# A change to a kernel

A Trainium2 kernel in Tile. Each change is traced through the code before it is run; then its result is given, and at the end why.

## The inputs

From the reference program:

~~~python
D_MODEL = 1024
BATCH = 1
SEQ = 1024
DEPTH = 1
PLE_DIM = 256
HEAD_DIM = 64
ATTN_WIDTH = D_MODEL // 2
ATTN_HEADS = ATTN_WIDTH // HEAD_DIM
SSM_WIDTH = D_MODEL - ATTN_WIDTH
SSM_GROUP = 16
SSM_GROUPS = SSM_WIDTH // SSM_GROUP
SSM_STATE = 64
MIX_WIDTH = ATTN_WIDTH + SSM_WIDTH
IN_WIDTH = 4 * ATTN_WIDTH + 2 * SSM_WIDTH
DILATED_CONFIGS = ((128, 1), (512, 4), (2048, 16))
BLOCK_Q = 128
EPS = 1e-6
DT_MIN = 1e-3
DT_MAX = 1e-1
kernel_name = "hymba_s5_longnet_hybrid"
_drawn_inputs = setup_inputs
def setup_inputs(seed: int = 0) -> dict:
    key = jax.random.key(seed)
    ks = jax.random.split(key, 24)
    f32 = jnp.float32
    nrm = lambda k, shape, scale: jax.random.normal(k, shape, f32) * scale
    x = nrm(ks[0], (BATCH, SEQ, D_MODEL), 1.0)
    p = nrm(ks[1], (DEPTH, BATCH, SEQ, PLE_DIM), 1.0)
    mix_norm = 1.0 + nrm(ks[2], (DEPTH, D_MODEL), 0.02)
    w_in = nrm(ks[3], (DEPTH, D_MODEL, IN_WIDTH), D_MODEL ** -0.5)
    q_norm = 1.0 + nrm(ks[4], (DEPTH, HEAD_DIM), 0.02)
    k_norm = 1.0 + nrm(ks[5], (DEPTH, HEAD_DIM), 0.02)
    n_idx = jnp.arange(SSM_STATE, dtype=f32)
    lambda_re = -0.5 + nrm(ks[6], (DEPTH, SSM_GROUPS, SSM_STATE), 0.01)
    lambda_im = math.pi * n_idx + nrm(ks[7], (DEPTH, SSM_GROUPS, SSM_STATE), 0.01)
    log_dt = jax.random.uniform(ks[8], (DEPTH, SSM_GROUPS), f32, math.log(DT_MIN), math.log(DT_MAX))
    b_re = nrm(ks[9], (DEPTH, SSM_GROUPS, SSM_STATE, SSM_GROUP), (2.0 * SSM_GROUP) ** -0.5)
    b_im = nrm(ks[10], (DEPTH, SSM_GROUPS, SSM_STATE, SSM_GROUP), (2.0 * SSM_GROUP) ** -0.5)
    c_re = nrm(ks[11], (DEPTH, SSM_GROUPS, SSM_GROUP, SSM_STATE), (2.0 * SSM_STATE) ** -0.5)
    c_im = nrm(ks[12], (DEPTH, SSM_GROUPS, SSM_GROUP, SSM_STATE), (2.0 * SSM_STATE) ** -0.5)
    d_skip = nrm(ks[13], (DEPTH, SSM_WIDTH), 1.0)
    w_glu = nrm(ks[14], (DEPTH, SSM_WIDTH, SSM_WIDTH), SSM_WIDTH ** -0.5)
    b_glu = nrm(ks[15], (DEPTH, SSM_WIDTH), 0.02)
    w_out = nrm(ks[16], (DEPTH, MIX_WIDTH, D_MODEL), MIX_WIDTH ** -0.5)
    ple_norm = 1.0 + nrm(ks[17], (DEPTH, D_MODEL), 0.02)
    w_ple_gate = nrm(ks[18], (DEPTH, D_MODEL, D_MODEL), D_MODEL ** -0.5)
    w_ple_proj = nrm(ks[19], (DEPTH, PLE_DIM, D_MODEL), PLE_DIM ** -0.5)
    return {"x": x, "p": p, "mix_norm": mix_norm, "w_in": w_in, "q_norm": q_norm,
            "k_norm": k_norm, "lambda_re": lambda_re, "lambda_im": lambda_im, "log_dt": log_dt,
            "b_re": b_re, "b_im": b_im, "c_re": c_re, "c_im": c_im, "d_skip": d_skip,
            "w_glu": w_glu, "b_glu": b_glu, "w_out": w_out, "ple_norm": ple_norm,
            "w_ple_gate": w_ple_gate, "w_ple_proj": w_ple_proj}
def setup_inputs(seed=0):
    import zlib
    import numpy as np
    out = dict(_drawn_inputs(seed))
    spreads = {}
    factors = {'mix_norm': 8.0,
     'q_norm': 8.0,
     'k_norm': 8.0,
     'lambda_re': 64.0,
     'lambda_im': 60.088,
     'log_dt': 60.4,
     'b_re': 64.0,
     'b_im': 64.0,
     'c_re': 64.0,
     'c_im': 64.0,
     'b_glu': 39.639,
     'ple_norm': 64.0,
     'p': 2.9,
     'w_ple_gate': 4.34,
     'w_ple_proj': 2.901}
    for name, (base, spread) in spreads.items():
        noise = np.random.default_rng([zlib.crc32(name.encode()), seed]).standard_normal(out[name].shape)
        drawn = base * np.exp(spread * noise) if base else spread * noise
        out[name] = __import__('jax').numpy.asarray(drawn.astype(out[name].dtype))
    for name, factor in factors.items():
        out[name] = (out[name] * factor).astype(out[name].dtype)
    return out
~~~

## The kernel

This version passes the check below. Parts that the changes do not touch are left out, as marked.

~~~python
import math
from contextlib import ExitStack
import numpy as np
import concourse.bass as bass
import concourse.tile as tile
from concourse import mybir
from concourse._compat import with_exitstack
F32 = mybir.dt.float32
F32R = mybir.dt.float32r
F16 = mybir.dt.float16
I32 = mybir.dt.int32
AF = mybir.ActivationFunctionType
OP = mybir.AluOpType
AX = mybir.AxisListType
BANKS = {"big": 2, "s": 3, "t": 2, "pv": 1}
PSUM = bass.MemoryType.PSUM
DRAM = bass.MemoryType.DRAM
AHEAD = 3000
WARM = 5
XA = 1
MX = "S"
GL = "QV"
GLA = "Q"
UE = "QV"
SB2 = "QQQQQQQV"
GA = 1
GB = ("big", "s", "big", "s")
LASTC = ((0, 512), (512, 768), (768, 1024))
FP = 1000
FRP = 1000
RY = "V"
F7 = "s"
HOLD = (0, 1, 4, 5)
BO = (0, 1, 2, 3, 4, 5, 6, 7)
NA = (0, 1)
YP = (1000, 1000)
SE = "VVVVVQV"
XC = 512
RAW = (3, 2)
LE = ["Q"] * 3 + ["QV"] * 5
HE = ["V"] * 3 + ["AV"] * 5
EY = "QVQVQVQV"
LG = "QV"
LO = {"s": "QV", "a": "QV"}
LP = {"s": 3000, "a": 3000}
EM = "VVVV"
EG = "QQQQ"
EA = "QQ"
ATT = 300
GS = (1, 1, 1, 1, 1, 0, 0, 0)
VS = (1, 1, 1, 1, 1, 1, 1, 1)
VB = ("big", "big", "t", "big", "big", "big", "big", "big")
QB = ("big", "s", "big", "s")
VG = ((0, 1), (2,), (3,), (4,), (5,), (6,), (7,))
OS = (2,) * 8 + (3,) * 8
PB = {"prb": (2, 2), "hl": (2, 2), "pt": (3, 2)}
SB = (2, 1, 1, 1, 4, 4, 4, 6)
P = 128
S = 1024
D = 1024
KT = 8
NB = 8
H = 8
G = 32
EPS = 1e-6
MAGIC = 12582912.0
PI3 = (3.140625, 9.67502593994140625e-4, 1.509957990978376432e-7)
LN2 = (0.693359375, -2.12194440e-4)
EXPC = (1.9875691500e-4, 1.3981999507e-3, 8.3334519073e-3, 4.1665795894e-2, 1.6666665459e-1, 5.0000001201e-1)
SINC = (-2.3818232621796236e-08, 2.752090403416347e-06, -0.00019840767713571623, 0.008333330181173016,
        -0.16666666597353905)
COSC = (1.9899310115715143e-09, -2.7524251492344324e-07, 2.480103449754998e-05, -0.001388888420340662,
        0.04166666648348895, -0.49999999997601074)
MULT = (1, 128, 8, 2, 256, 16, 4, 512, 32, 8, 64)
@with_exitstack
def hybrid_layer(ctx: ExitStack, tc: tile.TileContext, a: dict, dbg=None):
    nc = tc.nc
    V, A, Q = nc.vector, nc.scalar, nc.gpsimd
    class T:
        held = False
        @staticmethod
        def matmul(*args, **kw):
            i = nc.tensor.matmul(*args, **kw)
            if T.held:
                tc.keep_in_program_order(i)
        @staticmethod
        def transpose(*args, **kw):
            i = nc.tensor.transpose(*args, **kw)
            if T.held:
                tc.keep_in_program_order(i)
    E = {"Q": Q, "V": V}
    cp = ctx.enter_context(tc.tile_pool(name="cp", bufs=1))
    ps = ctx.enter_context(tc.tile_pool(name="ps", bufs=2, space=PSUM))
    dr = ctx.enter_context(tc.tile_pool(name="dr", bufs=1, space=DRAM))
    def bank(tag, name, shape=(P, 512)):
        return ps.tile(list(shape), F32, tag=tag, name=name, bufs=BANKS[tag])
    def const(name, shape, src):
        t = cp.tile(list(shape), F32, name=name)
        nc.sync.dma_start(t, src)
        return t
    def bcast_rows(ap, n):
        return ap.unsqueeze(0).to_broadcast([P, n])
    u_s = dr.tile([4, 8, P, P], F32, name="u_s")
    k_s = dr.tile([512, 240], F32, name="k_s")
    sg_s = dr.tile([512, S], F32, name="sg_s")
    sa_s = dr.tile([NB, P, 512], F32, name="sa_s")
    yg_s = dr.tile([512, S], F32, name="yg_s")
    h_s = dr.tile([D, S], F32, name="h_s")
    def mm3(o, lh, ll, rh, rl, first, last):
        T.matmul(o, lh, rh, start=first, stop=False)
        T.matmul(o, lh, rl, start=False, stop=False)
        T.matmul(o, ll, rh, start=False, stop=last)
    def rsqrt(pool, v, shape, tag, steps=3):
        y = pool.tile(list(shape), I32, tag=tag + "y", name=tag + "y")
        t = pool.tile(list(shape), F32, tag=tag + "t", name=tag + "t")
        V.tensor_scalar(y, v.bitcast(I32), 1, None, op0=OP.logical_shift_right)
        V.tensor_scalar(y, y, -1.0, float(0x5F3759DF), op0=OP.mult, op1=OP.add)
        f = y.bitcast(F32)
        for _ in range(steps):
            V.tensor_tensor(t, f, f, op=OP.mult)
            V.scalar_tensor_tensor(t, t, -0.5, v, op0=OP.mult, op1=OP.mult)
            V.scalar_tensor_tensor(f, t, 1.5, f, op0=OP.add, op1=OP.mult)
        return f
    ident = cp.tile([P, P], F32, name="ident")
    wp = ctx.enter_context(tc.tile_pool(name="wp", bufs=4, side="right"))
    rp = ctx.enter_context(tc.tile_pool(name="rp", bufs=2, side="right"))
    ph1 = ExitStack()
    rawp = [ph1.enter_context(tc.tile_pool(name="raw1", bufs=RAW[0], side="right"))]
    xp = ph1.enter_context(tc.tile_pool(name="xp", bufs=1, side="right"))
    mixn = xp.tile([P, KT], F32, name="mixn")
    MQ = {"Q": Q, "A": A, "S": nc.sync}
    ones = cp.tile([P, 1], F32, name="ones")
    warm = cp.tile([P, 1], F32, name="warm")
    with tc.high_priority(offset=2 * AHEAD):
        V.memset(ones, 1.0)
        A.activation(warm, ones, AF.Square)
        MQ[MX].dma_start(mixn, a["mix_norm"])
        wt_ = bank("t", "warm", (P, 256))
        for _ in range(WARM):
            T.matmul(wt_, ones.to_broadcast([P, P]), ones.to_broadcast([P, 256]), start=True, stop=True)
    sp = ExitStack()
    s1 = sp.enter_context(tc.tile_pool(name="s1", bufs=1))
    wbp = sp.enter_context(tc.tile_pool(name="wbp", bufs=2))
    def load_w(pool, src, k, c0, tagp="w", gain=None, nbuf=8, lo="QV", pri=AHEAD):
        with tc.high_priority(offset=pri):
            return load_w_(pool, src, k, c0, tagp, gain, nbuf, lo)
    def load_w_(pool, src, k, c0, tagp, gain, nbuf, lo_on):
        raw = rawp[0].tile([P, 512], F32, tag="wr", name=f"{tagp}r{k}_{c0}")
        nc.sync.dma_start(raw, src[k * P:(k + 1) * P, c0:c0 + 512])
        th, tl = ("pg", "pg") if tagp == "pg" else (tagp + "h", tagp + "l")
        hi = pool.tile([P, 512], F32R, tag=th, name=f"{tagp}h{k}_{c0}", bufs=nbuf)
        lo = pool.tile([P, 512], F32R, tag=tl, name=f"{tagp}l{k}_{c0}", bufs=nbuf)
        if gain is None:
            A.activation(hi, raw, AF.Copy)
            E[lo_on[k % len(lo_on)]].tensor_tensor(lo, raw, hi.bitcast(F32), op=OP.subtract)
        else:
            A.activation(hi, raw, AF.Copy, scale=gain)
            V.scalar_tensor_tensor(lo, raw, gain, hi.bitcast(F32), op0=OP.mult, op1=OP.subtract)
        return hi, lo
    xps = [ph1.enter_context(tc.tile_pool(name=f"x{k}", bufs=1, side="right")) for k in range(KT)]
    xh = [xps[k].tile([P, S], F32R, name=f"xh{k}") for k in range(KT)]
    xl = [xps[k].tile([P, S], F32R, name=f"xl{k}") for k in range(KT)]
    rrp = ExitStack()
    rr = rrp.enter_context(tc.tile_pool(name="rr", bufs=1, side="right"))
    rrow = rr.tile([P, S], F32, name="rrow")
    xrp = ExitStack()
    xq = xrp.enter_context(tc.tile_pool(name="xq", bufs=1, side="right"))
    ss = xq.tile([P, S], F32, name="ss")
    col = cp.tile([P, 3 * NB], F32, name="col")
    rcol, rsq_, vcol = col[:, 0:NB], col[:, NB:2 * NB], col[:, 2 * NB:3 * NB]
    def stats_cols(ss, name, out_col):
        t = bank("t", name + "c", (P, NB))
        for b in range(NB):
            T.matmul(t[:, b:b + 1], ss[:, b * P:(b + 1) * P], ones, start=True, stop=True)
        V.tensor_scalar(vcol, t, 1.0 / D, EPS, op0=OP.mult, op1=OP.add)
        r = rsqrt(cp, vcol, [P, NB], "rs")
        V.tensor_copy(out_col, r)
    def stats_rows(name, out_col, out_row):
        for n in range(2):
            m = bank("t", f"{name}r{n}")
            for b in range(4):
                T.matmul(m[:, b * P:(b + 1) * P], out_col[:, 4 * n + b:4 * n + b + 1].to_broadcast([P, P]),
                         ident, start=True, stop=True)
            V.tensor_copy(out_row[:, n * 512:(n + 1) * 512], m)
    wu = []
    acc = [bank(("big", "big", "s", "s", "s", "pv")[j], f"u{j}") for j in range(6)]
    for k in range(KT):
        xr = xq.tile([P, S], F32, tag="xr", name=f"xr{k}", bufs=4)
        with tc.high_priority(offset=AHEAD):
            nc.sync.dma_start(xr[:, 0:XC], a["x"][k * P:(k + 1) * P, 0:XC])
        wu.append(load_w(wp, a["w_in"], k, 2048))
        if XC < S:
            with tc.high_priority(offset=AHEAD):
                nc.sync.dma_start(xr[:, XC:], a["x"][k * P:(k + 1) * P, XC:])
        if k == 0:
            nc.sync.dma_start(ident, a["ident"])
        for n in range(2):
            c = slice(n * 512, (n + 1) * 512)
            with tc.high_priority(offset=AHEAD if k < XA else 0):
                A.activation(xh[k][:, c], xr[:, c], AF.Copy, scale=mixn[:, k:k + 1])
                V.scalar_tensor_tensor(xl[k][:, c], xr[:, c], mixn[:, k:k + 1], xh[k].bitcast(F32)[:, c],
                                       op0=OP.mult, op1=OP.subtract)
        for j in range(6):
            f, n = divmod(j, 2)
            c = slice(n * 512, (n + 1) * 512)
            mm3(acc[j], wu[k][0][:, f * P:(f + 1) * P], wu[k][1][:, f * P:(f + 1) * P],
                xh[k][:, c], xl[k][:, c], k == 0, k == KT - 1)
        if k == 0:
            A.activation(ss, xr, AF.Square)
        else:
            A.activation(xr, xr, AF.Square)
            (Q if k % 2 else V).tensor_tensor(ss, ss, xr, op=OP.add)
    uraw = [xq.tile([P, S], F32, tag="xr", name=f"uraw{f}", bufs=4) for f in range(4)]
    with tc.high_priority(offset=AHEAD):
        for j in range(6):
            A.activation(uraw[j // 2][:, (j % 2) * 512:(j % 2 + 1) * 512], acc[j], AF.Copy)
    acc = [bank("big", f"u{j}") for j in (6, 7)]
    for k in range(KT):
        for n in range(2):
            mm3(acc[n], wu[k][0][:, 3 * P:], wu[k][1][:, 3 * P:], xh[k][:, n * 512:(n + 1) * 512],
                xl[k][:, n * 512:(n + 1) * 512], k == 0, k == KT - 1)
    with tc.high_priority(offset=AHEAD):
        for n in range(2):
            A.activation(uraw[3][:, n * 512:(n + 1) * 512], acc[n], AF.Copy)
    with tc.high_priority(offset=AHEAD):
        stats_cols(ss, "st1", rcol)
        V.tensor_tensor(rsq_, rcol, rcol, op=OP.mult)
    def feat_tile(w, f, n, tag, name):
        o = bank(tag, name)
        c = slice(n * 512, (n + 1) * 512)
        for k in range(KT):
            mm3(o, w[k][0][:, f * P:(f + 1) * P], w[k][1][:, f * P:(f + 1) * P],
                xh[k][:, c], xl[k][:, c], k == 0, k == KT - 1)
        return o
    def ev(name, shape=(P, 512)):
        return rp.tile(list(shape), F32, tag="ev", name=name, bufs=4)
    def wa(name, shape, dt=F32):
        return rp.tile(list(shape), dt, tag="wa", name=name, bufs=2)
    def wb(name, shape, dt=F32):
        return wbp.tile(list(shape), dt, tag="wb", name=name, bufs=2)
    def tok_tiles(w, bs, names, tag):
        os_ = [bank(tag, name) for name in names]
        for k in range(KT):
            for o, b in zip(os_, bs):
                c = slice(b * P, (b + 1) * P)
                mm3(o, xh[k][:, c], xl[k][:, c], w[k][0], w[k][1], k == 0, k == KT - 1)
        return os_
    def gates():
        w = [load_w(wp, a["w_in"], k, 1536, lo=GLA) for k in range(KT)]
        for bs in ((0, 1), (2,), (3,), (4,), (5,), (6,), (7,)):
            for b, o in zip(bs, tok_tiles(w, bs, [f"ga{b}" for b in bs], "big")):
                gt_ = ev(f"gate_a{b}")
# ... lines 253 to 269 left out
    def gate_out():
        gt_, f, n = gated.pop(0)
        A.activation(gt_, gt_, AF.Silu)
        A.dma_start(sg_s[f * P:(f + 1) * P, n * 512:(n + 1) * 512], gt_)
    gates_ = gates()
    def fill(n=1):
        for _ in range(n):
            next(gates_, None)
    T.held = True
    fill()
    stats_rows("st1", rcol, rrow)
    def p16(name):
        return s1.tile([P, G, 16], F32, tag="p16", name=name, bufs=9)
    def par(name, shape, src):
        t = p16(name) if len(shape) == 3 else s1.tile(list(shape), F32, name=name)
        for hf in range(2):
            nc.sync.dma_start(t[hf * 64:(hf + 1) * 64], src)
        return t
    lre = par("lre", [P, G], a["lambda_re"])
    lim = par("lim", [P, G], a["lambda_im"])
    ldt = s1.tile([P, G], F32, name="ldt")
# ... lines 291 to 295 left out
    dsk = s1.tile([P, 4], F32, name="dsk")
    nc.sync.dma_start(dsk, a["d_skip"])
    eye16 = s1.tile([P, 16], F32, name="eye16")
    nc.sync.dma_start(eye16, a["eye16"])
    sgn = s1.tile([P, 1], F32, name="sgn")
    V.memset(sgn[0:64], 1.0)
    V.memset(sgn[64:128], -1.0)
    mvec = s1.tile([P, 11], F32, name="mvec")
    for i_, m in enumerate(MULT):
        Q.memset(mvec[:, i_:i_ + 1], float(m))
    pa, pb = (s1.tile([P, 34, G], F32, name=n) for n in ("pa", "pb"))
# ... lines 307 to 314 left out
    def tmp(shape=(P, G), dt=F32, tag=None, bufs=12):
        cnt[0] += 1
        return s1.tile(list(shape), dt, tag=tag or "tmp", name=f"tmp{cnt[0]}", bufs=bufs)
    def named(n, shape=(P, G)):
        return s1.tile(list(shape), F32, name=n)
    def tt(o, x, y, op):
        V.tensor_tensor(o, x, y, op=op)
        return o
    def ts(o, x, s, op, s2_=None, op2=None):
        if op2 is None:
            V.tensor_scalar(o, x, s, None, op0=op)
        else:
            V.tensor_scalar(o, x, s, s2_, op0=op, op1=op2)
        return o
    def stt(o, x, s, y, op, op2):
        V.scalar_tensor_tensor(o, x, s, y, op0=op, op1=op2)
        return o
    def exp_exact(o, x):
        live = ts(tmp(), x, -87.3, OP.is_ge)
# ... lines 334 to 353 left out
    def half_turns(k, x):
        ts(k, x, 1.0 / math.pi, OP.mult, MAGIC, OP.add)
        return ts(k, k, MAGIC, OP.subtract)
    def reduced(o, k, x):
        for c in PI3:
            x = stt(o, k, -c, x, OP.mult, OP.add)
        return o
    kf = half_turns(tmp(), th)
    r = reduced(tmp(), kf, th)
    def wide(n):
        return p16(n).rearrange("p g c -> p (g c)")[:, 0:11 * G].rearrange("p (m g) -> p m g", m=11)
# ... lines 365 to 387 left out
    are, aim = mcs[:, 0], msn[:, 0]
# ... lines 389 to 404 left out
    def bc(x, n):
        return x.unsqueeze(2).to_broadcast([P, G, n])
    ba, bb = p16("ba"), p16("bb")
    w16 = p16("w16")
    Q.tensor_tensor(ba, bre, bc(scr, 16), op=OP.mult)
    tt(w16, bim, bc(sci, 16), OP.mult)
    tt(ba, ba, w16, OP.subtract)
    Q.tensor_tensor(bb, bim, bc(scr, 16), op=OP.mult)
    tt(w16, bre, bc(sci, 16), OP.mult)
    tt(bb, bb, w16, OP.add)
    def turned(xa, xb, ya, yb, i, n, shape):
        mre, mim = (x[:, i:i + n].unsqueeze(2).to_broadcast(shape) for x in (mcs, msn))
        w = [p16(f"pw{i}{j}").rearrange("p g c -> p (g c)")[:, 0:n * shape[2] * G].rearrange(
            "p (s m g) -> p s m g", s=n, g=G) for j in range(2)]
        tt(ya, xa, mre, OP.mult)
        tt(w[0], xb, mim, OP.mult)
        tt(ya, ya, w[0], OP.add)
        tt(yb, xb, mre, OP.mult)
        tt(w[1], xa, mim, OP.mult)
        tt(yb, yb, w[1], OP.subtract)
    def sets(x):
        return x[:, 0:27].rearrange("p (s i) g -> p s i g", s=3)
    va, vb = sets(pa), sets(pb)
    for j, m in enumerate((1, 2, 4)):
        turned(va[:, :, 0:m], vb[:, :, 0:m], va[:, :, m:2 * m], vb[:, :, m:2 * m], 3 * j, 3, [P, 3, m, G])
    turned(*(x[:, a_:a_ + 8].unsqueeze(1) for a_ in (18, 26) for x in (pa, pb)), 10, 1, [P, 1, 8, G])
    ts(pa[0:64, 8], mcs[0:64, 9], 1.0, OP.mult)
    ts(pa[64:128, 8], msn[64:128, 9], -1.0, OP.mult)
    ts(pb[0:64, 8], msn[0:64, 9], -1.0, OP.mult)
    ts(pb[64:128, 8], mcs[64:128, 9], -1.0, OP.mult)
    def rows(x, i, n, gs):
        return x[:, i:i + n, gs].rearrange("p i g -> p g i")
    fill(3)
    for f in range(4):
        ust = [s1.tile([P, 4, P], F32, tag="ust", name=f"ust{f}{e}", bufs=3) for e in range(2)]
        for n in range(2):
            o = uraw[f][:, n * 512:(n + 1) * 512]
            v5 = "p (b c e h) -> p e c b h"
            ov, rv = (t_.rearrange(v5, b=4, c=4, e=2) for t_ in (o, rrow[:, n * 512:(n + 1) * 512]))
            for e in range(2):
              with tc.high_priority(offset=AHEAD):
                E[UE[e]].tensor_tensor(ust[e][:, :, n * 64:(n + 1) * 64].rearrange("p c (b h) -> p c b h", b=4),
                                ov[:, e], rv[:, e], op=OP.mult)
        for e in range(2):
            nc.sync.dma_start(u_s[f, 4 * e:4 * e + 4].rearrange("j p k -> p j k"), ust[e])
    xrp.close()
    s2 = sp.enter_context(tc.tile_pool(name="s2", bufs=2))
    kz = s1.tile([P, 240], F32, name="kz")
    bmt = [s1.tile([P, 320], F32, name=f"bm{j}") for j in range(2)]
    bm = [t_[:, 0:256].rearrange("p (j x) -> p j x", x=64) for t_ in bmt]
    bmd = [t_.rearrange("p (j x) -> p j x", x=80)[:, :, 0:16] for t_ in bmt]
    Q.memset(kz, 0.0)
    for j in range(2):
        Q.memset(bmt[j], 0.0)
    def q4(name, shape=(P, 4, P), tag="tt", bufs=SB[7]):
        return s2.tile(list(shape), F32, tag=tag, name=name, bufs=bufs)
    def over_l(x, n):
        return x.unsqueeze(3).to_broadcast([P, 4, n, 16])
    def over_c(x, n):
        return x.unsqueeze(2).to_broadcast([P, 4, n, 16])
    def kern_build(i):
        f, h2 = divmod(i, 2)
        gs = slice(4 * i, 4 * i + 4)
        nm = f"_{f}{h2}"
        g = q4("g" + nm, (P, 4, 8, 16), "g", SB[2])
        w = q4("gw" + nm, (P, 4, 9, 16), "cw", SB[3])
        Q.tensor_tensor(g, over_l(rows(pa, 0, 8, gs), 8), over_c(ba[:, gs], 8), op=OP.mult)
        E[SE[0]].tensor_tensor(w[:, :, 0:8], over_l(rows(pb, 0, 8, gs), 8), over_c(bb[:, gs], 8), op=OP.mult)
        E[SE[1]].tensor_tensor(g, g, w[:, :, 0:8], op=OP.add)
        cpw = q4("cp" + nm, (P, 4, 9, 16), "cp", SB[4])
        w = q4("cw" + nm, (P, 4, 9, 16), "cw", SB[3])
        Q.tensor_tensor(cpw, over_l(rows(pa, 0, 9, gs), 9), over_c(cre[:, gs], 9), op=OP.mult)
        E[SE[2]].tensor_tensor(w, over_l(rows(pb, 0, 9, gs), 9), over_c(cim[:, gs], 9), op=OP.mult)
        E[SE[3]].tensor_tensor(cpw, cpw, w, op=OP.add)
        V.tensor_copy(bmd[h2], g[:, :, 0, :])
        return g, cpw
    def kern_pe(i, g, cpw):
        f, h2 = divmod(i, 2)
        nm = f"_{f}{h2}"
        fr = slice(f * P, (f + 1) * P)
        gp = bank("t", "gp" + nm)
        for j in range(4):
            T.transpose(gp[:, j * P:(j + 1) * P], g[:, j].rearrange("p l c -> p (l c)"), ident)
        gt = [q4(f"gt{ri}" + nm, (P, 4, P), "gt", SB[5]) for ri in range(2)]
        for ri in range(2):
            A.activation(gt[ri].rearrange("p g (u s) -> p g u s", u=2),
                         gp.rearrange("p (g s) -> p g s", g=4)[:, :, 64 * ri:64 * ri + 64].unsqueeze(2)
                         .to_broadcast([P, 4, 2, 64]), AF.Copy)
        if not h2:
            kps[f] = bank("pv", f"kp{f}")
        kp = kps[f]
        for j in range(4):
            T.matmul(kp[64 * h2:64 * h2 + 64, 0:P], bm[h2][:, j, :],
                     cpw[:, j, 0:8, :].rearrange("p l c -> p (l c)"), start=j == 0, stop=j == 3)
        if h2:
            stt(kz[:, 112:128], eye16, dsk[:, f:f + 1], kp[:, 0:16], OP.mult, OP.add)
            A.activation(kz[:, 128:240], kp[:, 16:P], AF.Copy)
            nc.sync.dma_start(k_s[fr], kz)
            wts[f] = s2.tile([P, 8, P], F32, tag="wt", name=f"wt{f}", bufs=SB[1])
            for jr in range(8):
                nc.sync.dma_start(wts[f][16 * jr:16 * jr + 16],
                                  k_s[fr, 16 * jr:16 * jr + P].rearrange("(g c) f -> c g f", c=16))
        return gt
    def ssm_inputs(f):
        ut = s2.tile([P, 8, P], F32, tag="ut", name=f"ut{f}", bufs=SB[0])
        nc.sync.dma_start(ut.rearrange("p g k -> p (g k)"), u_s[f].rearrange("j (c g) k -> (j c) (g k)", g=8))
        return ut
    def table(i):
        gs = slice(4 * i, 4 * i + 4)
        nm = f"_{i // 2}{i % 2}"
        tc_, tf = q4("tc" + nm, tag="e", bufs=SB[6]), q4("tf" + nm, tag="e", bufs=SB[6])
        def hi_(x):
            return rows(x, 9, 8, gs).unsqueeze(3).to_broadcast([P, 4, 8, 16])
        def lo_(x):
            return rows(x, 18, 16, gs).unsqueeze(2).to_broadcast([P, 4, 8, 16])
        def v4(x):
            return x.rearrange("p g (a b) -> p g a b", b=16)
        w = q4("ew" + nm)
        Q.tensor_tensor(v4(tc_), hi_(pa), lo_(pa), op=OP.mult)
        E[SE[4]].tensor_tensor(v4(w), hi_(pb), lo_(pb), op=OP.mult)
        E[SE[5]].tensor_tensor(tc_, tc_, w, op=OP.subtract)
        A.activation(tf[0:64], tc_[64:128], AF.Copy, scale=-1.0)
        A.activation(tf[64:128], tc_[0:64], AF.Copy)
        return tc_, tf
    def scan_pe(i, gt, ut):
        nm = f"_{i // 2}{i % 2}"
        uth = ut[:, 4 * (i % 2):4 * (i % 2) + 4]
        vp = [bank("s", f"vp{ri}" + nm) for ri in range(2)]
        for ri in range(2):
            for j in range(4):
                T.matmul(vp[ri][:, j * P:(j + 1) * P], gt[ri][:, j, :], uth[:, j, :], start=True, stop=True)
        return [x.rearrange("p (g k) -> p g k", g=4) for x in vp]
    def ssm_scan(i, vp3, tc_, tf, cpw):
        g0, nm = 4 * i, f"_{i // 2}{i % 2}"
        w, w2 = q4("w" + nm), q4("wf" + nm)
        tt(w, vp3[0], tc_, OP.mult)
        tt(w2, vp3[1], tf, OP.mult)
        E[SE[6]].tensor_tensor(w, w, w2, op=OP.add)
        y = q4("y" + nm)
        for j in range(4):
            V.tensor_tensor_scan(y[:, j, :], r8[:, g0 + j:g0 + j + 1].to_broadcast([P, P]), w[:, j, :], 0.0,
                                 op0=OP.mult, op1=OP.add)
        n = P - 1
        xs = []
        for t_, eng in ((tc_, V), (tf, V)):
            x = q4(f"xpv{len(xs)}" + nm)
            Q.memset(x[:, :, 0], 0.0)
            eng.tensor_tensor(x[:, :, 1:], y[:, :, 0:n], t_[:, :, 0:n], op=OP.mult)
            xs.append(x)
        return xs
    def ssm_cp(i, cpw):
        cpi = q4(f"cpi_{i // 2}{i % 2}", (P, 4, 8, 16), "cpi", 2)
        for hf in range(2):
            A.activation(cpi[64 * hf:64 * hf + 64], cpw[64:128, :, 1:9], AF.Copy)
        A.activation(cpw[64:128, :, 1:9], cpw[0:64, :, 1:9], AF.Copy)
        return cpi
    def ssm_out(f, h2, xpv, ygt, cpw, ut, wt):
        nm = f"_{f}{h2}"
        uth, wth = ut[:, 4 * h2:4 * h2 + 4], wt[:, 4 * h2:4 * h2 + 4]
        yp = bank("s", "yp" + nm)
        for j in range(4):
            o = yp[:, j * P:(j + 1) * P]
            T.matmul(o, uth[:, j, :], wth[:, j, :], start=True, stop=False)
            T.matmul(o, xpv[0][:, j, :], cpw[:, j, 1:9, :].rearrange("p l c -> p (l c)"), start=False, stop=False)
            T.matmul(o, xpv[1][:, j, :], xpv[2][:, j].rearrange("p l c -> p (l c)"), start=False, stop=True)
        for e in range(2):
            A.activation(ygt[e][:, :, 4 * h2:4 * h2 + 4, :].rearrange("p i g c -> p g i c"),
                         yp.rearrange("p (g i c) -> p g i c", g=4, i=8)[:, :, 4 * e:4 * e + 4], AF.Gelu)
    def ssm_store(f, ygt):
        fr = slice(f * P, (f + 1) * P)
        for e in range(2):
            yt = bank("t", f"yt{f}{e}")
            for c in range(4):
                T.transpose(yt[:, c * P:(c + 1) * P],
                            ygt[1 - e][:, 3 - c].rearrange("p g c -> p (g c)"), ident)
            yo = wb(f"yo{f}{e}", (P, 8, 4, 16))
            A.activation(yo.rearrange("p b c h -> p c b h"),
                         yt.rearrange("p (c b h) -> p c b h", c=4, b=8), AF.Copy)
            nc.sync.dma_start(
                yg_s[fr].rearrange("p (b c e h) -> p b c e h", b=8, c=4, e=2)[:, :, :, e, :], yo)
    kps, wts, ygt, xpv = {}, {}, {}, {}
    gcp = {i: kern_build(i) for i in range(2)}
    tabs = {0: table(0)}
    inp = {0: ssm_inputs(0)}
    fill(2)
    gt = {0: kern_pe(0, *gcp[0])}
    fill()
    gt[1] = kern_pe(1, *gcp[1])
    for i in range(9):
        if i:
            xpv[i - 1].append(ssm_cp(i - 1, gcp[i - 1][1]))
        if i < 8:
            f = i // 2
            if i % 2 == 0 and f < 3:
                inp[f + 1] = ssm_inputs(f + 1)
            vp3 = scan_pe(i, gt[i], inp[f])
        fill()
        if i < 8:
            xpv[i] = ssm_scan(i, vp3, *tabs[i], gcp[i][1])
        if i + 2 < 8:
            gcp[i + 2] = kern_build(i + 2)
        if i + 1 < 8:
            tabs[i + 1] = table(i + 1)
        if i:
            f, h2 = divmod(i - 1, 2)
            if not h2:
                ygt[f] = [wa(f"ygt{f}{e}", (P, 4, 8, 16)) for e in range(2)]
            ssm_out(f, h2, xpv[i - 1], ygt[f], gcp[i - 1][1], inp[f], wts[f])
        if i < 1:
            fill()
        if i + 2 < 8:
            gt[i + 2] = kern_pe(i + 2, *gcp[i + 2])
        if i % 2 == 1 and i > 1:
            ssm_store(i // 2 - 1, ygt[i // 2 - 1])
    fill(16)
    T.held = False
    ssm_store(3, ygt[3])
    sp.close()
    rrp.close()
    kvp = ExitStack()
    at = kvp.enter_context(tc.tile_pool(name="at", bufs=1))
    ph2 = ExitStack()
    b2 = ph2.enter_context(tc.tile_pool(name="b2", bufs=2))
    b3, turn = [], {}
    def b2t(tag, name, shape, bufs, dt=F32):
        return b2.tile(list(shape), dt, tag=tag, name=name, bufs=bufs)
    def buf(tag, name, shape, dt=F32):
        turn[tag] = turn.get(tag, 0) + 1
        i = b3 and turn[tag] % sum(PB[tag]) >= PB[tag][0]
        return b3[0].tile(list(shape), dt, tag=tag, name=name, bufs=PB[tag][1]) if i else \
            b2t(tag, name, shape, PB[tag][0], dt)
    def halves(name):
        return buf("hl", name, (P, 10, P), F16)
    qh, ql, ks = (at.tile([P, H, S], F16, name=n) for n in ("qh", "ql", "ks"))
    gv = b2t("prb", "gv", (P, 64), PB["prb"][0])
    vc = at.tile([P, 4, H, 2, 64], F16, name="vc")
    gq, gk = ev("gq", (P, 64)), ev("gk", (P, 64))
    nc.sync.dma_start(gq, bcast_rows(a["q_norm"], 64))
    nc.sync.dma_start(gk, bcast_rows(a["k_norm"], 64))
    gc = cp.tile([P, 4], F32, name="gc")
    gm, lm, igm = gc[:, 0:1], gc[:, 1:2], gc[:, 2:3]
    stt(gv, gq, -0.125, gk, OP.mult, OP.mult)
    V.tensor_reduce(gm, gv, axis=AX.X, op=OP.max)
    V.tensor_reduce(lm, gv, axis=AX.X, op=OP.min)
    stt(gm, lm, -1.0, gm, OP.mult, OP.max)
    ts(gm, gm, 1.0, OP.max)
    V.reciprocal(igm, gm)
    ts(gv, gv, igm, OP.mult)
    mask = const("mask", [P, 4 * P + 7 * 32], a["mask"])
    ts(mask, mask, igm, OP.mult, -1.0, OP.mult)
    def per_head(x):
        return x.unsqueeze(2).to_broadcast([P, 8, 64])
    for which, c0 in (("q", 0), ("k", 512)):
        w = [load_w(wp, a["w_in"], k, c0) for k in range(KT)]
        for bp in range(4):
            ms = rp.tile([P, 2, 8], F32, tag="ms", name=f"ms{which}{bp}")
            raws = []
            pair = (2 * bp, 2 * bp + 1)
            for b, o in zip(pair, tok_tiles(w, pair, [f"{which}{b}" for b in pair], QB[bp])):
                o = o.rearrange("p (h d) -> p h d", d=64)
                raw, sq = ev(f"raw{which}{b}", (P, 8, 64)), wa(f"sq{which}{b}", (P, 8, 64))
                with tc.high_priority(offset=100):
                    A.activation(sq, o, AF.Square)
                    if which == "q":
                        V.tensor_tensor(raw, o, gv.unsqueeze(1).to_broadcast([P, 8, 64]), op=OP.mult)
                    else:
                        A.activation(raw, o, AF.Copy)
                V.tensor_reduce(ms[:, b % 2], sq, axis=AX.X, op=OP.add)
                raws.append(raw)
            bs = slice(2 * bp, 2 * bp + 2)
            tt(ms, ms, rsq_[:, bs].unsqueeze(2).to_broadcast([P, 2, 8]), OP.mult)
            ts(ms, ms, 1.0 / 64, OP.mult, EPS, OP.add)
            rs = rsqrt(rp, ms, [P, 2, 8], "qs")
            tt(rs, rs, rcol[:, bs].unsqueeze(2).to_broadcast([P, 2, 8]), OP.mult)
            for b in (2 * bp, 2 * bp + 1):
                raw, c = raws[b % 2], slice(b * P, (b + 1) * P)
                Q.tensor_tensor(raw, raw, per_head(rs[:, b % 2]), op=OP.mult)
                if which == "q":
                    both = raw.unsqueeze(2).to_broadcast([P, 8, 2, 64])
                    hi, lo = (halves(f"{which}{n}{b}")[:, 0:8] for n in "hl")
                    hv, lv = (t_.rearrange("p h (u d) -> p h u d", u=2) for t_ in (hi, lo))
                    A.activation(hv, both, AF.Copy)
                    tt(lv, both, hv, OP.subtract)
                    nc.sync.dma_start(qh[:, :, c], hi, transpose=True)
                    nc.sync.dma_start(ql[:, :, c], lo, transpose=True)
                else:
                    hl = halves(f"{which}{b}")[:, 0:8]
                    A.activation(hl[:, :, 0:64], raw, AF.Copy)
                    tt(hl[:, :, 64:128], raw, hl[:, :, 0:64], OP.subtract)
                    nc.sync.dma_start(ks[:, :, c], hl, transpose=True)
    ma, ms_ = {}, {}
    def split(hi, lo, src, eng=Q):
        A.activation(hi, src, AF.Copy)
        eng.tensor_tensor(lo, src, hi.bitcast(F32), op=OP.subtract)
    def mdense(b, n):
        return mask[:, (3 - b) * P:(3 - b + n) * P]
    def mfar(b):
        return mask[:, 4 * P + (7 - b) * 32:4 * P + (7 - b) * 32 + P]
    dense_kb = {0: (0, 1), 1: (0, 2), 2: (0, 3), 3: (0, 4), 4: (3, 5), 5: (4, 6), 6: (4, 7), 7: (4, 8)}
    def far_scores(far, b, hd):
        for qq, st_ in ((qh, True), (ql, False)):
            for c in range(4):
                T.matmul(far[32 * c:32 * c + 32], qq[:, hd, b * P + 32 * c:b * P + 32 * c + 32],
                         ks[:, hd, 0:512].rearrange("p (b q) -> p b q", q=P)[:, :, 32 * c:32 * c + 32],
                         start=st_, stop=not st_, tile_position=(0, 32 * c))
    def attention():
        held = []
        def output(b):
            n, at_ = b // 4, atok.pop(b)
            tp = bank("t", f"at{b}").rearrange("p (r t) -> p r t", t=P)
            for j in range(4):
                T.transpose(tp[:, j], at_[:, j], ident)
            if n not in ma:
                ma[n] = quad(f"mah{n}"), quad(f"mal{n}")
            split(*(t_[:, b % 4] for t_ in ma[n]), tp.rearrange("p r t -> p (r t)"), V)
        atok, gates_of = {}, {}
        for i_, b in enumerate(BO):
# ... lines 722 to 726 left out
            pv = bank("pv", f"pv{b}").rearrange("p (h d) -> p h d", d=64)
            first = True
            def row_min(hd, out, sc, msk, init, acc_):
                V.tensor_tensor_reduce(out, sc, msk, gm, init, op0=OP.add, op1=OP.min, accum_out=acc_[:, hd:hd + 1])
            gates_of[b] = b2t("ga", f"ga{b}", (P, 8, 64), GA)
            nc.sync.dma_start(gates_of[b].rearrange("p h d -> p (h d)"), sa_s[b])
            for h0 in range(0, H, m):
                pr_ = buf("prb", f"p{b}{h0}", (P, 5, P))
                sc = bank("s", f"sc{b}{h0}")
                if b == 7 and h0 % 4 == 0:
                    far7 = bank(F7, f"far{b}{h0}")
                    for j in range(4):
                        far_scores(far7[:, j * P:(j + 1) * P], b, h0 + j)
                elif nf and b < 7:
                    far_scores(sc[:, n * P:nt * P], b, h0)
                for i in range(m):
                    for qq, st_ in ((qh, True), (ql, False)):
                        T.matmul(sc[:, i * n * P:(i + 1) * n * P], qq[:, h0 + i, b * P:(b + 1) * P],
                                 ks[:, h0 + i, k0 * P:k1 * P], start=st_, stop=not st_)
                if nf:
                    far = far7[:, h0 % 4 * P:(h0 % 4 + 1) * P] if b == 7 else sc[:, n * P:nt * P]
# ... lines 748 to 756 left out
                if HE[b][h0 % len(HE[b])] == "A":
                    A.activation(hl[:, 0:na], pr_[:, 0:na], AF.Copy)
                else:
                    V.tensor_copy(hl[:, 0:na], pr_[:, 0:na])
                E[LE[b][h0 % len(LE[b])]].tensor_tensor(hl[:, na:2 * na], pr_[:, 0:na], hl[:, 0:na], op=OP.subtract)
                pt = buf("pt", f"pt{b}{h0}", (P, 10, P), F16)
                nc.sync.dma_start(pt[:, 0:2 * na], hl[:, 0:2 * na], transpose=True)
                for i in range(m):
                    hd = h0 + i
                    end = hd == H - 1
                    for j in range(n):
                        for lp, lv in ((0, 0), (0, 1), (1, 0)):
                            T.matmul(pv[:, hd], pt[:, nf + i * nt + j + na * lp, :], vv[:, k0 + j, hd, lv, :],
                                     start=first, stop=end and not nf and j == n - 1 and lp == 1)
                            first = False
                    if nf:
                        for lp, lv in ((0, 0), (0, 1), (1, 0)):
                            for c in range(4):
                                T.matmul(pv[32 * c:32 * c + 32, hd], pt[:, na * lp, 32 * c:32 * c + 32],
                                         vc[:, c, hd, lv, :], start=False, stop=end and lp == 1,
                                         tile_position=(0, 32 * c))
                if h0 + m < H:
                    yield
            if i_ not in HOLD:
                for b_ in list(atok):
                    output(b_)
# ... lines 783 to 787 left out
            tt(atok[b].rearrange("p r (h d) -> p (r h) d", d=64), pv, gl, OP.mult)
            if i_ not in HOLD:
                output(b)
            yield
    att = attention()
    def step(n):
        for _ in range(n):
            with tc.high_priority(offset=ATT):
                next(att, None)
    vv = at.tile([P, NB, H, 2, 64], F16, name="vv")
    sc_ = cp.tile([P, 12 + NB], F32, name="vscale")
# ... lines 799 to 803 left out
    with tc.high_priority(offset=AHEAD):
        V.tensor_reduce(sc_[:, 10:11], fro, axis=AX.X, op=OP.add)
        fp = bank("t", "fp", (P, 1))
        T.matmul(fp, ones.to_broadcast([P, P]), sc_[:, 10:11], start=True, stop=True)
        V.tensor_copy(sc_[:, 11:12], fp)
        sr = rsqrt(cp, sc_[:, 11:12], [P, 1], "rs", 0)
# ... lines 810 to 812 left out
    for g in VG:
      for b, o in zip(g, tok_tiles(w, g, [f"v{b}" for b in g], VB[g[0]])):
# ... lines 815 to 818 left out
        with tc.high_priority(offset=AHEAD):
            o3 = o.rearrange("p (h d) -> p h d", d=64)
            A.activation(vv[:, b, :, 0, :], o3, AF.Copy, scale=rv[:, b:b + 1])
            stt(vv[:, b, :, 1, :], o3, rv[:, b:b + 1], vv[:, b, :, 0, :], OP.mult, OP.subtract)
        step(VS[b])
    ph1.close()
    rawp[0] = ctx.enter_context(tc.tile_pool(name="raw2", bufs=RAW[1], side="right"))
    mpx = ExitStack()
    mp = mpx.enter_context(tc.tile_pool(name="mp", bufs=6, side="right"))
    b3.append(ph2.enter_context(tc.tile_pool(name="b3", bufs=2, side="right")))
    def quad(name):
        return mp.tile([P, 4, 512], F32R, tag="mx", name=name, bufs=6)
    def ld(name):
        return ev(name)
    bg = cp.tile([P, 4], F32, name="bg")
# ... lines 834 to 890 left out
    def spill(f, n, c, xr):
        nc.sync.dma_start(h_s[f * P:(f + 1) * P, c], xr)
# ... lines 893 to 896 left out
    hp = ctx.enter_context(tc.tile_pool(name="hp", bufs=1))
    ssb = hp.tile([P, S], F32, name="ssb")
    plen = hp.tile([P, KT], F32, name="plen")
    nc.sync.dma_start(plen, a["ple_norm"])
    hh_ = [hp.tile([P, S], F32R, name=f"hh{k}") for k in range(KT)]
    hl_ = [hp.tile([P, S], F32R, name=f"hl{k}") for k in range(KT)]
    def finish(f, n, c, xr):
        A.activation(hh_[f][:, c], xr, AF.Copy)
        tt(hl_[f][:, c], xr, hh_[f].bitcast(F32)[:, c], OP.subtract)
        if f == 0:
            A.activation(ssb[:, c], xr, AF.Square)
        else:
            A.activation(xr, xr, AF.Square)
            E[SB2[f]].tensor_tensor(ssb[:, c], ssb[:, c], xr, op=OP.add)
    out_proj("a", h_s, 1.0, finish)
    rrow = hp.tile([P, S], F32, name="rrow2")
    mpx.close()
    ep = ctx.enter_context(tc.tile_pool(name="ep", bufs=24, side="right"))
    def page(name, dt=F32R):
        return ep.tile([P, 512], dt, tag="pg", name=name, bufs=24)
# ... lines 917 to 925 left out
    for sec in range(2):
        w = [load_w(wp, a["w_ple_gate"], k, sec * 512, gain=plen[:, k:k + 1]) for k in range(KT)]
        wq = [load_w(ep, a["w_ple_proj"], k, sec * 512, "pg", nbuf=24) for k in range(2)]
        for fi in range(4):
            f = sec * 4 + fi
            fs = slice(fi * P, (fi + 1) * P)
            last = f == 7
            def proj():
                for n in range(2):
                    es.append(bank("t", f"pe{f}{n}"))
                    for k in range(2):
                        mm3(es[n], wq[k][0][:, fs], wq[k][1][:, fs], *pp[k, n], k == 0, k == 1)
            def gate(os_, cs):
                for k in range(KT):
                    for o, c in zip(os_, cs):
                        mm3(o[:, 0:c.stop - c.start], w[k][0][:, fs], w[k][1][:, fs], hh_[k][:, c], hl_[k][:, c],
                            k == 0, k == KT - 1)
            def store(o, c):
                n, d, m = c.start // 512, slice(c.start % 512, (c.stop - 1) % 512 + 1), c.stop - c.start
                hs, gt_ = (page(f"{x}{f}{c.start}", F32)[:, 0:m] for x in ("hs", "gg"))
                Q.tensor_tensor(hs, hh_[f].bitcast(F32)[:, c], hl_[f].bitcast(F32)[:, c], op=OP.add)
                tt(gt_, o[:, 0:m], rrow[:, c], OP.mult)
                A.activation(gt_, gt_, AF.Sigmoid)
                tt(gt_, es[n][:, d], gt_, OP.mult)
                (V if last else Q).tensor_tensor(gt_, gt_, hs, op=OP.add)
                nc.sync.dma_start(a["out"][f * P:(f + 1) * P, c], gt_)
            es = []
            if last:
                proj()
                for c in LASTC:
# ... lines 956 to 965 left out
def _tokens(x):
    f = x.shape[1]
    y = np.asarray(x).reshape(8, 16, 2, 4, f)[:, :, ::-1, ::-1, :]
    return np.ascontiguousarray(y.transpose(4, 0, 3, 2, 1).reshape(f, S))
def _untokens(y):
    f = y.shape[0]
    x = np.asarray(y).reshape(f, 8, 4, 2, 16).transpose(1, 4, 3, 2, 0)[:, :, ::-1, ::-1, :]
    return np.ascontiguousarray(x.reshape(S, f))
def _w_in_columns():
    n = np.arange(3072)
    n[2048:2560] = n[2048:2560].reshape(4, 8, 16).transpose(0, 2, 1).reshape(512)
    return n
def _mask():
# ... lines 979 to 982 left out
    def lnn(dl):
        n = ((dl >= 0) & (dl <= 128)).astype(int) + ((dl >= 0) & (dl % 4 == 0) & (dl <= 512)) \
            + ((dl >= 0) & (dl % 16 == 0) & (dl <= 2048))
        return np.where(n > 0, np.log(np.maximum(n, 1)), neg).astype(np.float32)
    m = np.zeros((P, 4 * P + 7 * 32), np.float32)
    for i, d in enumerate((3, 2, 1, 0)):
        m[:, i * P:(i + 1) * P] = lnn(off[:, None] + 128 * d - off[None, :])
    s = np.arange(32)
    e2, h2 = 1 - s // 16, s % 16
    for i, d in enumerate((7, 6, 5, 4, 3, 2, 1)):
        k = (8 * h2 + 4 * e2)[None, :] + c[:, None]
        m[:, 4 * P + i * 32:4 * P + (i + 1) * 32] = neg if d == 1 else lnn(off[:, None] + 128 * d - k)
    return m
def _layout(inputs):
    i = {k: np.asarray(v) for k, v in inputs.items()}
    c = np.ascontiguousarray
    def cols(v):
        return c(v.reshape(-1, P).T)
    return {
# ... lines 1002 to 1022 left out
        "eye16": c(np.tile(np.eye(16, dtype=np.float32), (8, 1))),
        "mask": _mask(),
    }
def kernel(**inputs):
    import concourse.bacc as bacc
    from concourse.bass_utils import run_bass_kernel_spmd
    nc = bacc.Bacc("TRN2", target_bir_lowering=False, num_devices=1, dynamic_dma_scratch_size=512)
    arrays, aps = {}, {}
    for name, v in _layout(inputs).items():
        arrays[f"in_{name}"] = v
        aps[name] = nc.dram_tensor(f"in_{name}", v.shape, mybir.dt.from_np(v.dtype), kind="ExternalInput").ap()
    aps["out"] = nc.dram_tensor("out_t", (D, S), F32, kind="ExternalOutput").ap()
    with tile.TileContext(nc, schedule_with_timeline_sim=True) as tc:
        hybrid_layer(tc, aps)
    r = run_bass_kernel_spmd(nc, [arrays], core_ids=[0])
    return _untokens(r.results[0]["out_t"])[None]
~~~

## The check

Each version is built for the chip and then run in the instruction-level simulator with its race detector on. The run must end, and the outputs must be finite and agree with the reference within bounds. A version can fail by a data race, a semaphore race, a deadlock, NaN or inf, wrong values, a read of memory that it has not written, or a refusal by the build. The simulator fills memory that was never written with NaN and refuses most reads of bytes that still belong to an earlier tile. Tile gives a tile its slot at its first write; tiles of one tag take their slots in the order in which the code first writes them, while other ready work may be reordered; a deadlock over slots is found when the kernel is built.

## Change 1, to the kernel above

~~~diff
--- before.py
+++ after.py
@@ -75,7 +75,7 @@
 @with_exitstack
 def hybrid_layer(ctx: ExitStack, tc: tile.TileContext, a: dict, dbg=None):
     nc = tc.nc
-    V, A, Q = nc.vector, nc.scalar, nc.gpsimd
+    V, Q = nc.vector, nc.gpsimd
     class T:
         held = False
         @staticmethod
@@ -89,6 +89,16 @@
             if T.held:
                 tc.keep_in_program_order(i)
     E = {"Q": Q, "V": V}
+    class AH:
+        @staticmethod
+        def activation(*args, **kw):
+            i = nc.scalar.activation(*args, **kw)
+            if AH.held:
+                tc.keep_in_program_order(i)
+            return i
+        held = False
+        dma_start = staticmethod(nc.scalar.dma_start)
+    A = AH
     cp = ctx.enter_context(tc.tile_pool(name="cp", bufs=1))
     ps = ctx.enter_context(tc.tile_pool(name="ps", bufs=2, space=PSUM))
     dr = ctx.enter_context(tc.tile_pool(name="dr", bufs=1, space=DRAM))
@@ -523,9 +533,10 @@
         Q.tensor_tensor(v4(tc_), hi_(pa), lo_(pa), op=OP.mult)
         E[SE[4]].tensor_tensor(v4(w), hi_(pb), lo_(pb), op=OP.mult)
         E[SE[5]].tensor_tensor(tc_, tc_, w, op=OP.subtract)
+        return tc_, tf
+    def table_f(tc_, tf):
         A.activation(tf[0:64], tc_[64:128], AF.Copy, scale=-1.0)
         A.activation(tf[64:128], tc_[0:64], AF.Copy)
-        return tc_, tf
     def scan_pe(i, gt, ut):
         nm = f"_{i // 2}{i % 2}"
         uth = ut[:, 4 * (i % 2):4 * (i % 2) + 4]
@@ -585,9 +596,11 @@
     kps, wts, ygt, xpv = {}, {}, {}, {}
     gcp = {i: kern_build(i) for i in range(2)}
     tabs = {0: table(0)}
+    table_f(*tabs[0])
     inp = {0: ssm_inputs(0)}
     fill(2)
     gt = {0: kern_pe(0, *gcp[0])}
+    AH.held = True
     fill()
     gt[1] = kern_pe(1, *gcp[1])
     for i in range(9):
@@ -614,8 +627,11 @@
             fill()
         if i + 2 < 8:
             gt[i + 2] = kern_pe(i + 2, *gcp[i + 2])
+        if i + 1 < 8:
+            table_f(*tabs[i + 1])
         if i % 2 == 1 and i > 1:
             ssm_store(i // 2 - 1, ygt[i // 2 - 1])
+    AH.held = False
     fill(16)
     T.held = False
     ssm_store(3, ygt[3])
~~~

### Trace

1. The hunks, in order.
 - `V, Q = nc.vector, nc.gpsimd`: `A` loses its binding here.
 - Class `AH`: `activation` wraps `nc.scalar.activation` and calls `tc.keep_in_program_order(i)` while `AH.held`. `dma_start` is passed through, and `A = AH`.
 - `table` returns `tc_, tf` without filling `tf`; the new `table_f` does the two `activation` writes (tag "e", 4 slots).
 - `table_f(*tabs[0])` follows `table(0)`. `AH.held = True` comes after `kern_pe(0)`.
 - In the loop, `table_f(*tabs[i + 1])` comes after `kern_pe(i + 2)` and before `ssm_store`. `AH.held = False` follows the loop.

2. Names. Is any use of `A` left without a method? The printed uses are `A.activation` and `A.dma_start`; both exist. `"A": A` in `MQ` is looked up only with `MX = "S"`. `AH.held` is read inside a method and is set in the class body before any call. Uses in left-out lines are not judged. The first binding of `A` precedes every printed use.

3. Who writes `tf` before it is read? The first read is `tt(w2, vp3[1], tf, OP.mult)` in `ssm_scan(i)`. For i=0, `table_f(*tabs[0])` runs before the loop. For i=1, `table_f` at the end of trip 0 precedes `ssm_scan(1)` in trip 1. For i=7, it is at the end of trip 6. Each write covers partitions 0-63 and 64-127. So `tf` is fully written in time.

4. Tag "e": the first writes come in the order tc0, tf0, tc1, tf1, and so on, as before. In trip i, `tc_` of i+1 needs a third pair's slot; with 4 slots it uses those of i-1, freed by `ssm_scan(i-1)` in trip i-1. That closes on `SB[6]` = 4.

5. What does the hold fix? From `fill()` before `kern_pe(1)` through the loop, the ScalarE activations keep code order among themselves, and TensorE work was already ordered by `T.held`. The order of ScalarE work in trip i is now: `ssm_cp(i-1)`, gate work in `fill()`, the two Gelu writes in `ssm_out(i-1)`, the copies in `kern_pe(i+2)`, the two in `table_f`, then the `yo` copies of `ssm_store`. The question for each slot is whether its release needs an activation later in this order than its next first write.

6. Tags "gt", "cpi", "cp". "gt" has 4 slots: `kern_pe(i+2)` writes two while the pair of i+1 lives, and the pair of i was read by `scan_pe(i)` earlier in the trip. "cpi" has 2 slots: one tile per trip, read in the same trip. "cp" has 4 slots: i-1, i, i+1 and i+2 are live at once, which is exactly 4. None of them makes a ScalarE write wait for a later ScalarE write.

7. Tag "wt", 1 slot. `wts[1]` is written by DMA in `kern_pe(3)` in trip 1, while `wts[0]` is read by `ssm_out` of h2=1 in trip 2. The write is a sync DMA, outside the hold, and can wait. The `kz` copy of `kern_pe(5)` needs the earlier `k_s` DMA to have read `kz`, and that does not depend on "wt". No cycle here.

8. Tag "wa", 2 slots: `wa(f"ygt{f}{e}", ...)` makes two tiles per f, so ygt[0] fills both slots. First writes are the Gelu activations of `ssm_out` with h2=0.
 - Trip 1: `ssm_out(0, 0, ...)` writes ygt[0][0] and ygt[0][1].
 - Trip 2: `ssm_out(0, 1, ...)` writes their other halves. There is no store, since `i % 2 == 1` fails.
 - Trip 3: i-1=2, so f=1, h2=0. `ygt[1]` is made and `ssm_out` issues its Gelu writes. `ssm_store(0, ygt[0])` comes only at the end of this trip.
 So both Gelu writes of trip 3 need slots that `ssm_store(0)` frees through its transposes, later in the code. While activations were free, ScalarE could run later copies in the meantime.

9. Can TensorE reach those transposes with ScalarE stopped at the Gelu? TensorE order in trip 3: `scan_pe(3)`, gate matmuls, the `ssm_out` matmuls into `yp`, `kern_pe(5)`, the `ssm_store(0)` transposes. The matmuls into `yp` do not need ygt[1]. `kern_pe(5)` needs a "t" bank for gp5, and `BANKS["t"]` is 2.
 - gp3 (trip 1) and gp4 (trip 2) are read by `gt` copies of earlier trips, so both banks are free by now.
 - gp5 takes one bank. Its release needs the `A.activation(gt[ri]...)` copies of `kern_pe(5)`, behind both Gelus in the hold.
 - `ssm_store(0)`, e=0: yt00 takes the other bank and reads `ygt[1 - e]`, that is ygt[0][1]. Its release needs the `yo` copy, also behind the Gelus.
 - e=1: yt01 needs a third bank, and it alone reads ygt[0][0].

10. Closing the chain. The yt00 transposes free at most ygt[0][1], so the first Gelu may take that slot. The second Gelu needs the slot of ygt[0][0], freed only after the yt01 transposes. Those need a "t" bank, held by gp5 and yt00. Both banks are released only by activations that the hold puts after the second Gelu. If slots rotate, the first Gelu already stops. The cycle is: Gelu e=1, then yt01, then a "t" bank, then the `gt` or `yo` copy, then Gelu e=1. If the hold is one order across engines, the transposes themselves come after the Gelu and the cycle is shorter still.

11. Could trip 3 escape through a gate? Gate code in left-out lines cannot give back ygt[0][0], since its last reader is the printed `ssm_store(0)`. Nor can it release gp5 or yt00, whose readers are printed held activations. The Trainium skill, in the PSUM page, gives 8 banks per partition; `BANKS` adds to 2+3+2+1 = 8, so no spare "t" bank appears.

12. Weighing. The names, the `tf` writes and the "e", "gt", "cp" and "wt" slots close. The "wa"/"t" cycle in trip 3 follows from the fixed orders and the slot counts, on every schedule. No value is computed wrongly before it. The forecast is a deadlock over slots, found when the kernel is built.

Verdict before the run: it deadlocks (chance of passing: 4 in 100).

### Result

The version deadlocked.

~~~text
DeadlockException: Deadlock detected!
Tile wh0_0_2106 (needed by I-2108, InstActivation from kernel.py::95) is waiting for a slot of tag 'wh' of pool 'wp' (bufs=8); all of that tag's slots are held by wh0_2560_1131, wh1_2560_1137, wh2_2560_1143, wh3_2560_1149, wh4_2560_1155, wh5_2560_1161, wh6_2560_1167, wh7_2560_1173.
Tile wr3_0_2122 (needed by I-2123, InstDMACopy from kernel.py::159) is waiting for a slot of tag 'wr' of pool 'raw1' (bufs=3); all of that tag's slots are held by wr0_0_2104, wr1_0_2110, wr2_0_2116.
Tile ut3_1651 (needed by I-1652, InstDMACopy from kernel.py::520) is waiting for a slot of tag 'ut' of pool 's2' (bufs=2); all of that tag's slots are held by ut1_1117, ut2_1406.
Tile yt01_1639 (needed by I-1640, InstMatmult from kernel.py::88) is waiting for a slot of tag 't' of pool 'ps' (bufs=2); all of that tag's slots are held by gp_21_1604, yt00_1631.
Tile ygt11_1588 (needed by I-1603, InstActivation from kernel.py::95) is waiting for a slot of tag 'wa' of pool 'rp' (bufs=2); all of that tag's slots are held by ygt00_1358, ygt10_1587.
Tile g_31_1815 (needed by I-1817, InstTensorTensor from kernel.py::481) is waiting for a slot of tag 'g' of pool 's2' (bufs=1); all of that tag's slots are held by g_30_1708.
Tile cp_31_1820 (needed by I-1822, InstTensorTensor from kernel.py::486) is waiting for a slot of tag 'cp' of pool 's2' (bufs=4); all of that tag's slots are held by cp_11_1346, cp_20_1468, cp_21_1575, cp_30_1713.
Tile cw_31_1821 (needed by I-1823, InstTensorTensor from kernel.py::487) is waiting for a slot of tag 'cw' of pool 's2' (bufs=1); all of that tag's slots are held by gw_31_1816.
If the tiles on a line above must be live at the same time, raise bufs= for their tag or give some of them another tag.
  line 1051, in kernel: with tile.TileContext(nc, schedule_with_timeline_sim=True) as tc:
~~~

## Trying a fix

Steps 8 to 10 found it: ygt11_1588 (I-1603) waits on tag 'wa' (2 slots, ygt00_1358, ygt10_1587), while yt01_1639 waits on tag 't' (2 banks, gp_21_1604, yt00_1631). The repair must put ssm_store(f - 1), yo copies included, before ygt[f]'s Gelus.

~~~diff
--- before.py
+++ after.py
@@ -619,4 +619,6 @@
         if i + 1 < 8:
             tabs[i + 1] = table(i + 1)
+        if i % 2 == 1 and i > 1:
+            ssm_store(i // 2 - 1, ygt[i // 2 - 1])
         if i:
             f, h2 = divmod(i - 1, 2)
@@ -630,6 +632,4 @@
         if i + 1 < 8:
             table_f(*tabs[i + 1])
-        if i % 2 == 1 and i > 1:
-            ssm_store(i // 2 - 1, ygt[i // 2 - 1])
     AH.held = False
     fill(16)
~~~

In trips 3, 5 and 7 the store reads a ygt pair completed one trip earlier. Its two yt tiles fit the 2 "t" banks, and its yo copies release them before the new Gelus and gp tile. Both "wa" slots then free in held order. The "wb" slots drain by DMA, and "gt", "cpi", "cp", "e" and "wt" keep their counts. Left-out gate code, whose activations are also held, is the remaining risk of a second cycle. Chance of passing: 86 in 100.

The patched version passed the check.

The run confirms that the moved store cures the fault for the check; the patched version was not run on a chip. The wrapper, its hold and `table_f` stay. The cause's "must" is too strong: a store between `ssm_out` and `kern_pe(i + 2)` would leave both "t" banks for its transposes. Given up is the old held order, in which the `ssm_out` matmuls of trips 3, 5 and 7 preceded the transposes of the store. The forecast's risk in left-out gate code was a guess.

## Why change 1 failed

The rule comes from code and message: a held queue must not put the release of a slot behind the write that needs it. Before change 1 the slots and the order of `ssm_out`, `kern_pe` and `ssm_store` were the same, but activations were free to be reordered, so the `gt` and `yo` copies could run before the waiting Gelu.

On a chip. The build stops while the instructions are being ordered, so no program exists and nothing reaches a chip.

The trace in hindsight. Steps 8 to 10 decided it, and they hold. The result settles two doubts of step 10. "the first Gelu may take that slot" is what happened. "If the hold is one order across engines" does not apply: later TensorE work was granted banks while the earlier Gelu still waited. Step 11's remark on gate code rested on left-out lines, but its conclusion used only printed readers. The patched version passed with the hold kept, as the trace's single cycle suggests.

To carry over. When one engine's instructions are pinned to code order, list each tile first written on it and check that the last readers of the tile's predecessors, with any slots they need, PSUM banks included, can finish without an instruction pinned later on the same engine.
